# A change to a kernel

A Trainium2 kernel in raw Bass. Each change is traced through the code before it is run; then its result is given, and at the end why.

## The inputs

From the reference program:

~~~python
D_MODEL = 1024
BATCH = 1
SEQ = 512
DEPTH = 2
GRID_W = 64
HA = 8
DA = 64
QB = 128
T5_BUCKETS = 32
T5_MAX_DIST = 128
HB = 16
DB = D_MODEL // HB
NA_ROWS = 8
NA_COLS = 16
D_FF = 2816
PLE_DIM = 256
EPS = 1e-6
kernel_name = "hybrid_diffattn_natten_macaron_encoder"
_drawn_inputs = setup_inputs
def setup_inputs(seed: int = 0) -> dict:
    key = jax.random.key(seed)
    ks = jax.random.split(key, 24)
    n_a = (DEPTH + 1) // 2
    n_b = DEPTH // 2
    f32 = jnp.float32
    nrm = lambda k, shape, s: (jax.random.normal(k, shape, f32) * s)
    return {
        "x": nrm(ks[0], (BATCH, SEQ, D_MODEL), 1.0),
        "p": nrm(ks[1], (DEPTH, BATCH, SEQ, PLE_DIM), 1.0),
        "norm_gains": 1.0 + nrm(ks[2], (DEPTH, 4, D_MODEL), 0.02),
        "w_ffn_in": nrm(ks[3], (DEPTH, 2, D_MODEL, 2 * D_FF), D_MODEL ** -0.5),
        "w_ffn_out": nrm(ks[4], (DEPTH, 2, D_FF, D_MODEL), D_FF ** -0.5),
        "t5_table": nrm(ks[5], (T5_BUCKETS, HA), 0.1),
        "a_w_qkv": nrm(ks[6], (n_a, D_MODEL, 3 * D_MODEL), D_MODEL ** -0.5),
        "a_w_o": nrm(ks[7], (n_a, HA * 2 * DA, D_MODEL), D_MODEL ** -0.5),
        "a_q_gain": 1.0 + nrm(ks[8], (n_a, DA), 0.02),
        "a_k_gain": 1.0 + nrm(ks[9], (n_a, DA), 0.02),
        "a_lambda": nrm(ks[10], (n_a, 4, DA), 0.1),
        "a_subln_gain": 1.0 + nrm(ks[11], (n_a, 2 * DA), 0.02),
        "b_w_qkv": nrm(ks[12], (n_b, D_MODEL, 3 * D_MODEL), D_MODEL ** -0.5),
        "b_w_o": nrm(ks[13], (n_b, HB * DB, D_MODEL), D_MODEL ** -0.5),
        "b_q_gain": 1.0 + nrm(ks[14], (n_b, DB), 0.02),
        "b_k_gain": 1.0 + nrm(ks[15], (n_b, DB), 0.02),
        "b_rpb": nrm(ks[16], (n_b, HB, 2 * NA_ROWS - 1, 2 * NA_COLS - 1), 0.1),
        "w_ple_gate": nrm(ks[17], (DEPTH, D_MODEL, D_MODEL), D_MODEL ** -0.5),
        "b_ple_gate": nrm(ks[18], (DEPTH, D_MODEL), 0.01),
        "w_ple_proj": nrm(ks[19], (DEPTH, PLE_DIM, D_MODEL), PLE_DIM ** -0.5),
    }
def setup_inputs(seed=0):
    import zlib
    import numpy as np
    out = dict(_drawn_inputs(seed))
    spreads = {}
    factors = {'a_q_gain': 5.059,
     'a_k_gain': 4.429,
     'a_subln_gain': 4.496,
     'b_q_gain': 8.0,
     'b_k_gain': 8.0,
     'b_rpb': 20.034,
     'b_ple_gate': 38.0}
    for name, (base, spread) in spreads.items():
        noise = np.random.default_rng([zlib.crc32(name.encode()), seed]).standard_normal(out[name].shape)
        drawn = base * np.exp(spread * noise) if base else spread * noise
        out[name] = __import__('jax').numpy.asarray(drawn.astype(out[name].dtype))
    for name, factor in factors.items():
        out[name] = (out[name] * factor).astype(out[name].dtype)
    return out
~~~

## The kernel

This version passes the check below. Parts that the changes do not touch are left out, as marked.

~~~python
import math
from contextlib import ExitStack
import numpy as np
import concourse.bass as bass
from concourse import mybir
F32 = mybir.dt.float32
F32R = mybir.dt.float32r
ALU = mybir.AluOpType
ACT = mybir.ActivationFunctionType
P = 128
DEPTH = 2
D = 1024
S = 512
FF = 2816
PLE = 256
EPS = 1e-6
GRID_W = 64
ROWS = S // GRID_W
NA_COLS = 16
T5_BUCKETS = 32
T5_MAX_DIST = 128
HA = 8
DH = 64
HB = 16
DT = D // P
FT = FF // P
PT = PLE // P
# ... lines 28 to 38 stand in the diff
BIAS_TYPE = [0, 1, 1, 2]
V_STARTS_A = [0, P, 2 * P, 3 * P]
V_STARTS_B = [0, P, 64, 192, 320, 256, 384]
V_OF_BLOCK = [(0, 1), (2, 3), (3, 4), (5, 6)]
RELCOLS = 2 * NA_COLS - 1
RELROWS = 2 * ROWS - 1
ZM_COLS = 47
ZM_PITCH = 16 * ZM_COLS * ROWS + 128
ZU_PITCH = 16 * RELCOLS * ROWS
REL = 2 * S
# ... lines 49 to 60 left out
FIRST = {}
# ... lines 62 to 65 left out
def trunk(nc, ins, out):
    base = (nc.sbuf_base + 31) // 32 * 32
    with ExitStack() as ctx:
        def sem(name):
            return ctx.enter_context(nc.semaphore(name))
        top = [base]
        def place(name, shape, dt, at=None):
            cur = top if at is None else at
            t = nc.alloc_sbuf_tensor_at(name, shape, dt, offset=cur[0])
            cur[0] += -(-int(np.prod(shape[1:])) * 4 // 32) * 32
            return t
# ... lines 77 to 82 left out
        inv_rms = place("inv_rms", (P, S), F32)
        sum_sq = place("sum_sq", (P, S), F32)
        square = [place(f"square{i}", (P, S), F32) for i in range(2)]
        consts = place("consts", (P, 3 * P), F32)
        ident, ones, head_ones = consts[:, 0:P], consts[:, P:2 * P], consts[:, 2 * P:3 * P]
        gains = place("gains", (P, DEPTH * 4 * DT), F32)
        gate_bias = place("gate_bias", (P, DEPTH * DT), F32)
        head_gains = place("head_gains", (P, 8), F32)
        eps = place("eps", (P, 2), F32)
        lam = place("lam", (P, 8), F32)
# ... lines 93 to 97 left out
        shared = top[0]
        c = [shared]
        act_hi = place("act_hi", (P, FT, S), F32R, c)
        act_lo = place("act_lo", (P, FT, S), F32R, c)
        g_buf = [place(f"g_buf{i}", (P, S), F32, c) for i in range(2)]
        u_buf = [place(f"u_buf{i}", (P, S), F32, c) for i in range(2)]
# ... lines 104 to 112 stand in the diff
        qk_hi = place("qk_hi", (P, 2, 2, S), F32R, c)
        qk_lo = place("qk_lo", (P, 2, 2, S), F32R, c)
        at_hi = place("at_hi", (P, NQ, S), F32R, c)
        at_lo = place("at_lo", (P, NQ, S), F32R, c)
# ... lines 117 to 126 left out
        ends.append(c[0])
        c = [mid]
        vB_hi = place("vB_hi", (P, 7, P), F32R, c)
        vB_lo = place("vB_lo", (P, 7, P), F32R, c)
# ... lines 131 to 137 stand in the diff
        ends.append(c[0])
        c = [shared + (FT - 2) * S * 4]
        one_hot = place("one_hot", (T5_BUCKETS, REL), F32, c)
# ... lines 141 to 146 stand in the diff
        t5_rows = nc.dram_tensor("t5_rows", [HA, P * REL], F32, kind="Internal").ap()
        rel_m_rows = nc.dram_tensor("rel_m_rows", [ROWS, HB, ZM_PITCH], F32, kind="Internal").ap()
        rel_u_rows = nc.dram_tensor("rel_u_rows", [ROWS, HB, ZU_PITCH], F32, kind="Internal").ap()
# ... lines 150 to 156 stand in the diff
        chunk_done = sem("chunk_done")
        eps_set = sem("eps_set")
        lam_step = sem("lam_step")
        lam_exp = sem("lam_exp")
        t5_product = sem("t5_product")
        t5_copied = sem("t5_copied")
        rel_set = sem("rel_set")
        rel_in = sem("rel_in")
        rows_stored = sem("rows_stored")
# ... lines 166 to 172 left out
        rms_ready = sem("rms_ready")
        inv_ready = sem("inv_ready")
# ... lines 175 to 180 left out
        p_in = sem("p_in")
        p_hi_ready = sem("p_hi_ready")
        p_lo_ready = sem("p_lo_ready")
# ... lines 184 to 187 left out
        h_turned = sem("h_turned")
        out_stored = sem("out_stored")
        masks_set = sem("masks_set")
        NORM = {}
# ... lines 192 to 194 left out
        def split_hi(act, n, shift=0, whole=False):
            if n >= CHUNKS:
                return
            s, size = n % RING, SLOT if whole else BLOCKS[n] * P
            k = n // RING + 1
            rounds = shift // RING if isinstance(shift, int) else None
            turn = (k + rounds) * 16 if rounds is not None else k * 16 + shift * (16 // RING)
            act.wait_ge(w_in[s], turn)
            if n >= RING:
                act.wait_ge(chunk_done, n - RING + 1 + shift)
            act.copy(w_hi[s][:, 0:size], w_raw[s][:, 0:size]).then_inc(hi_ready, 1)
# ... lines 206 to 214 left out
        def norm_act_high(act, nu, m):
            act.activation(x_hi[:, m, :], h[:, m, :], ACT.Identity,
                           scale=gains[:, nu * DT + m:nu * DT + m + 1]).then_inc(xh_ready, 1)
        def norm_act_square(act, nu, m):
            if nu * DT + m >= 2:
                act.wait_ge(sq_added, nu * DT + m - 1)
            act.activation(square[m % 2][:], h[:, m, :], ACT.Square).then_inc(sq_ready, 1)
        def norm_act(act, nu, m):
# ... lines 223 to 231 stand in the diff
            dve.scalar_tensor_tensor(out=x_lo[:, m, :], in0=h[:, m, :],
                                     scalar=gains[:, n:n + 1],
                                     in1=x_hi[:, m, :].bitcast(F32),
                                     op0=ALU.mult, op1=ALU.subtract).then_inc(xl_ready, 1)
        def norm_dve_add(dve, nu, m):
            n = nu * DT + m
            if m == 0:
                dve.memset(sum_sq[:], 0.0).then_inc(sum_zero, 1)
                dve.wait_ge(sum_zero, nu + 1)
            else:
                dve.wait_ge(sq_added, n)
            dve.wait_ge(sq_ready, n + 1)
            dve.tensor_tensor(sum_sq[:], sum_sq[:], square[m % 2][:], ALU.add).then_inc(sq_added, 1)
        def norm_dve(dve, nu, m):
# ... lines 246 to 254 stand in the diff
            pe.wait_ge(sq_added, DT * (nu + 1))
            pe.matmul(ps[:, B_SUM, :], ones, sum_sq[:], start=True, stop=True).then_inc(sq_summed, 1)
        def ffn_in_pe(pe, l, j):
            n0, f = FIRST["in", l, j], 2 * l + j
            nu = NORM[l, 2 * j]
            def pair(s, n, p, first):
                for part, b0 in ((0, B_MAIN), (1, B_SIDE)):
                    slot = (2 * s + part) % RING
                    pe.wait_ge(lo_ready, n + part + 1)
                    if not (first and f == 0):
                        pe.wait_ge(g_scaled if part == 0 else u_scaled, p - 1)
                    for k in range(DT):
                        if first and part == 0:
                            pe.wait_ge(xl_ready, nu * DT + k + 1)
                        mm = block(pe, ps[:, b0 + s, :], slot, k, x_hi[:, k, :], x_lo[:, k, :],
                                   k == 0, k == DT - 1)
                    mm.then_inc(chunk_done, 1)
# ... lines 272 to 278 left out
        def ffn_in_act(act, l, j):
            n0, f = FIRST["in", l, j], 2 * l + j
            def pair(s, i, n, shift, p, ahead):
                if ahead:
                    split_hi(act, n + 4, shift)
                act.wait_ge(g_scaled, p + 1)
                act.activation(g_buf[s][:], g_buf[s][:], ACT.Silu).then_inc(silu_ready, 1)
                if ahead:
                    split_hi(act, n + 5, shift)
                act.wait_ge(prod_ready, p + 1)
                act.copy(act_hi[:, i, :], u_buf[s][:]).then_inc(act_hi_ready, 1)
            if f > 0:
# ... lines 291 to 298 stand in the diff
            if f == 0:
# ... lines 300 to 314 stand in the diff
                dve.tensor_scalar(head_gains[:, g:g + 1], head_gains[:, g:g + 1], f, None,
                                  ALU.mult).then_inc(eps_set, 1)
            dve.wait_ge(eps_set, 4)
            for i in range(2):
                dve.tensor_tensor_reduce(out=lam_in[:, 2 * i * DH:(2 * i + 1) * DH],
                                         in0=lam_in[:, 2 * i * DH:(2 * i + 1) * DH],
                                         in1=lam_in[:, (2 * i + 1) * DH:(2 * i + 2) * DH],
                                         scale=1.0, scalar=0.0, op0=ALU.mult, op1=ALU.add,
                                         accum_out=lam[:, i:i + 1]).then_inc(lam_step, 1)
# ... lines 324 to 331 left out
        def ffn_in_dve(dve, l, j):
            n0, f = FIRST["in", l, j], 2 * l + j
            def pair(s, n, p, i):
                dve.wait_ge(chunk_done, n + 1)
                dve.tensor_tensor(g_buf[s][:], ps[:, B_MAIN + s, :], inv_rms[:],
                                  ALU.mult).then_inc(g_scaled, 1)
                dve.wait_ge(chunk_done, n + 2)
                dve.tensor_tensor(u_buf[s][:], ps[:, B_SIDE + s, :], inv_rms[:],
                                  ALU.mult).then_inc(u_scaled, 1)
                dve.wait_ge(silu_ready, p + 1)
                dve.wait_ge(u_scaled, p + 1)
                dve.tensor_tensor(u_buf[s][:], g_buf[s][:], u_buf[s][:],
                                  ALU.mult).then_inc(prod_ready, 1)
                dve.wait_ge(act_hi_ready, p + 1)
                dve.tensor_tensor(act_lo[:, i, :], u_buf[s][:], act_hi[:, i, :].bitcast(F32),
                                  ALU.subtract).then_inc(act_lo_ready, 1)
# ... lines 348 to 355 left out
        def ffn_out_pe(pe, l, j):
            n0, f = FIRST["out", l, j], 2 * l + j
            def tile(par, n, freed, first):
                for q in range(4):
                    pe.wait_ge(lo_ready, n + q + 1)
                    if first:
                        pe.wait_ge(act_lo_ready, f * FT + OUT_CUTS[q + 1])
                    if q == 0 and freed is not None:
                        pe.wait_ge(h_new, freed)
                    for b in range(OUT_CUTS[q + 1] - OUT_CUTS[q]):
                        k = OUT_CUTS[q] + b
                        mm = block(pe, ps[:, B_OUT + par, :], q, b, act_hi[:, k, :],
                                   act_lo[:, k, :], k == 0, k == FT - 1)
                    mm.then_inc(chunk_done, 1)
            h0 = h_count[l, "ffn", j]
            if f == 0:
                pe.wait_ge(t5_copied, 2)
            tile(0, n0, None, True)
            tile(1, n0 + 4, None, False)
            with pe.Fori(1, DT // 2) as r:
                for par in range(2):
                    tile(par, r * 8 + (n0 + 4 * par), r * 2 + (h0 + par - 1), False)
        def ffn_out_act(act, l, j):
            n0, h0 = FIRST["out", l, j], h_count[l, "ffn", j]
            for m in range(DT):
                for q in range(4):
# ... lines 382 to 387 stand in the diff
                dve.scalar_tensor_tensor(out=h[:, m, :], in0=ps[:, banks[m], :],
                                         scalar=factor, in1=h[:, m, :],
# ... lines 390 to 395 stand in the diff
        O_PARTS = (1, 4)
        def wo_block(pe, l, m, k):
            return block(pe, ps[:, WO_BANK[m], :], m % RING, k, o_hi[:, k, :], o_lo[:, k, :],
# ... lines 399 to 407 stand in the diff
                    if m == 0:
                        pe.wait_ge(x["o_lo_ready"], WO_DEEP * O_PARTS[l])
                    if m < 2:
                        pe.wait_ge(x["proj_taken"], 3 * DT - 1 + m)
                    if WO_BANK[m] == B_SIDE + 1:
# ... lines 413 to 446 stand in the diff
            for m in range(DT):
                par = m % 2
                for q in range(2):
                    pe.wait_ge(lo_ready, n0 + 2 * m + q + 1)
                    if m >= 2 and q == 0:
                        pe.wait_ge(t_ready, l * DT + m - 1)
                    for b in range(half):
                        k = q * half + b
                        s = (2 * m + q) % RING
                        if k < DT:
                            if m == 0:
                                pe.wait_ge(xl_ready, nu * DT + k + 1)
                            mm = block(pe, ps[:, B_MAIN + par, :], s, b, x_hi[:, k, :],
                                       x_lo[:, k, :], k == 0, k == DT - 1)
                        else:
                            e = k - DT
                            if m == 0 and e == 0:
                                pe.wait_ge(p_lo_ready, l + 1)
                            mm = block(pe, ps[:, B_SIDE + par, :], s, b, p_hi[:, e, :],
                                       p_lo[:, e, :], e == 0, e == PT - 1)
                    mm.then_inc(chunk_done, 1)
                if m == 0:
                    norm_pe(pe, nu)
        def gate_act(act, l):
            n0 = FIRST["gate", l, 0]
            def turn_tokens(m):
                act.wait_ge(h_out_ready, l * DT + m + 1)
                act.copy(h[:, m, :].rearrange("p (c r) -> p c r", r=ROWS),
                         h_out[:, m, :].rearrange("p (r c) -> p c r", r=ROWS)
                         ).then_inc(h_turned, 1)
# ... lines 477 to 530 stand in the diff
                     "head_newton", "qk_normed", "qk_hi_ready", "qk_lo_ready", "s_done", "s_biased", "max_ready",
                     "exp_ready", "sum_inv", "sum_lam", "minus_ready", "a_ready", "t_done",
                     "at_hi_ready", "at_lo_ready", "pv_done", "o_copied", "o_sq", "o_summed",
                     "o_ln", "o_exp", "o_normed", "o_hi_ready", "o_lo_ready", "vt_done",
                     "v_hi_ready", "v_lo_ready", "bias_in"]
            X.append({n: (sem(f"{n}_{'AB'[l]}") if n != "bias_in" else
                          [sem(f"bias_in{i}_{'AB'[l]}") for i in range(2)]) for n in names})
        def is_step(t, n):
            return isinstance(t, int) and t == n
        def attn_pe(pe, l, t, par, proj, attn, prev):
# ... lines 541 to 544 left out
            nu = NORM[l, 1]
            first, last = is_step(t, -1), is_step(t, DT - 1)
            T1 = t + 1
            def segment(i):
# ... lines 549 to 552 left out
                for blk in range(SEG_CUTS[i], SEG_CUTS[i + 1]):
# ... lines 554 to 556 left out
                    if b == 0:
                        pe.wait_ge(lo_ready, T1 * 4 + (n0 + q + 1))
                    if k == 0 and not (first and w < 2):
                        pe.wait_ge(x["proj_taken"], T1 * 3 + (w - 1))
                    if first and w == 0:
                        pe.wait_ge(xl_ready, nu * DT + k + 1)
                    mm = block(pe, dst, q, b, x_hi[:, k, :], x_lo[:, k, :], k == 0, k == DT - 1)
                    if blk in (DT - 1, 2 * DT - 1):
                        mm.then_inc(x["proj_done"], 1)
                    if b == QKV_CHUNK - 1:
                        mm.then_inc(chunk_done, 1)
                    if first and blk == DT:
                        norm_pe(pe, nu)
            def scores(i):
# ... lines 571 to 576 left out
                k0, nk = (0, S) if A else (WINDOW[i], BW)
                for step, (q, k) in enumerate(((qk_hi, qk_hi), (qk_hi, qk_lo), (qk_lo, qk_hi))):
                    for c in range(2):
                        rows = slice(c * DH, (c + 1) * DH)
                        mm = pe.matmul(ps[:, B_OUT + c, 0:nk], q[rows, par, 0, i * P:(i + 1) * P],
# ... lines 582 to 584 left out
            def turn(T, i):
# ... lines 586 to 590 left out
                for k in range(4):
                    if A:
                        src = s_buf[i % 2][:, 0, k * P:(k + 1) * P]
                    else:
                        src = s_buf[i % 2][:, k % 2, (k // 2) * P:(k // 2 + 1) * P]
                    mm = pe.transpose(ps[:, B_SUM, k * P:(k + 1) * P], src, ident)
                mm.then_inc(x["t_done"], 1)
            def values_a():
                pe.wait_ge(x["at_lo_ready"], t * 4)
                for k in range(4):
                    mm = triple(pe, ps[:, B_LAST, :], v_hi[:, k, :], v_lo[:, k, :],
                                at_hi[:, k, :], at_lo[:, k, :], k == 0, k == 3)
                mm.then_inc(x["pv_done"], 1)
            def values_b(T, i):
                pe.wait_ge(x["at_lo_ready"], T * 4 + (i + 1))
                if i == 0 and not is_step(T, 0):
                    pe.wait_ge(x["o_lo_ready"], T * 4 - 2)
# ... lines 608 to 610 left out
                for kt in range(2):
                    vt = V_OF_BLOCK[i][kt]
                    mm = triple(pe, ps[:, b, (i % 2) * BW:(i % 2 + 1) * BW],
# ... lines 614 to 616 left out
                if i % 2 == 1:
                    mm.then_inc(x["pv_done"], 1)
            def turn_values():
# ... lines 620 to 623 left out
                for k, st in enumerate(starts):
                    b, kk = (B_SUM, k) if k < 4 else (B_LAST, k - 4)
                    if k == 4 and prev:
                        pe.wait_ge(x["o_lo_ready"], t * 4 - 2)
                    mm = pe.transpose(ps[:, b, kk * P:(kk + 1) * P], v_buf[:, st:st + P], ident)
                    if k == 3 or k == len(starts) - 1:
                        mm.then_inc(x["vt_done"], 1)
            def head_sums(w):
# ... lines 632 to 634 left out
                if w == 0 and prev and not A:
                    pe.wait_ge(x["o_lo_ready"], t * 4)
                pe.matmul(ps[:, B_SIDE + w, :], head_ones, qk_sq[:, w, :], start=True,
                          stop=True).then_inc(x["head_summed"], 1)
            segment(0)
            scores(0)
            if prev:
                turn(t - 1, 3)
# ... lines 643 to 660 stand in the diff
            if attn:
                turn(t, 0)
                head_sums(0)
            scores(2)
# ... lines 665 to 680 left out
        def attn_act(act, l, t, par, proj, attn, prev, shift=0, t_rep=None):
# ... lines 682 to 700 left out
            def turned_hi(T, i):
                act.wait_ge(x["t_done"], T * 4 + (i + 1))
                if A:
                    dst = at_hi[:, :, i * P:(i + 1) * P]
                    src = ps[:, B_SUM, :].rearrange("p (k q) -> p k q", k=4)
                else:
                    dst, src = at_hi[:, i, :], ps[:, B_SUM, :]
                act.copy(dst, src).then_inc(x["at_hi_ready"], 1)
            def output_b(T, half):
                act.wait_ge(x["pv_done"], T * 2 + (half + 1))
                b = B_LAST if half == 0 else B_SIDE
                for c in range(2):
                    rows = slice(c * DH, (c + 1) * DH)
                    src = ps[rows, b, :].rearrange("p (i c q) -> p i c q", i=2, c=2)[:, :, c, :]
                    dst = o_hi[rows, T, half * BW:(half + 1) * BW].rearrange(
                        "p (i q) -> p i q", i=2)
                    act.copy(dst, src).then_inc(x["o_hi_ready"], 1)
# ... lines 718 to 722 left out
            def head_rsqrt(w):
# ... lines 724 to 730 left out
                act.activation(qk_sq[:, w, :], qk_sq[:, w, :], ACT.Exp, scale=-0.5
                               ).then_inc(x["head_exp"], 1)
                act.wait_ge(x["head_exp"], n)
                act.activation(qk_y2[:, w, :], qk_sq[:, w, :], ACT.Square
                               ).then_inc(x["head_y2"], 1)
            def qk_high(w):
                if proj:
                    act.wait_ge(x["qk_normed"], T1 * 2 + w + 1)
                    act.copy(qk_hi[:, 1 - par, w, :], qk_buf[:, w, :]
                             ).then_inc(x["qk_hi_ready"], 1)
# ... lines 741 to 747 stand in the diff
            if prev:
                turned_hi(t - 1, 3)
            exps(0)
            head_square(0)
            weights(1)
            if prev and A:
                act.wait_ge(x["pv_done"], t)
                act.copy(sum_sq[:], ps[:, B_LAST, :]).then_inc(x["o_copied"], 1)
                act.wait_ge(x["o_copied"], t)
                act.activation(square[0][:], sum_sq[:], ACT.Square).then_inc(x["o_sq"], 1)
# ... lines 758 to 798 left out
        def attn_dve(dve, l, t, par, proj, attn, prev):
# ... lines 800 to 805 left out
            def bias_max(i):
# ... lines 807 to 812 left out
                for c in range(2):
                    if A:
                        src = ps[:, B_OUT + c, :]
# ... lines 816 to 818 left out
                    else:
                        src = ps[:, B_OUT + c, 0:BW]
# ... lines 821 to 944 left out
            if prev and A:
                dve.wait_ge(x["o_hi_ready"], t)
                dve.tensor_tensor(o_lo[:, t - 1, :], sum_sq[:], o_hi[:, t - 1, :].bitcast(F32),
                                  ALU.subtract).then_inc(x["o_lo_ready"], 1)
# ... lines 949 to 966 left out
        def attention(step, eng, l):
            step(eng, l, -1, 1, True, False, False)
            step(eng, l, 0, 0, True, True, False)
            with eng.Fori(0, DT // 2 - 1) as r:
# ... lines 971 to 974 left out
        blk = ctx.enter_context(nc.Block())
        @blk.sync
        def _(sp):
            def stream(n, shift, src):
                s, size = n % RING, BLOCKS[n] * P
# ... lines 980 to 994 stand in the diff
            def bias_a(t, par):
                sp.dma_start(biasA[par][:],
                             t5_rows[t, P - 1:P - 1 + P * (REL - 1)].rearrange(
                                 "(p m) -> p m", m=REL - 1)[:, 0:A_BIAS]
                             ).then_inc(X[0]["bias_in"][par], 16)
            def bias_b(t, par):
                def rows(src, width, start, c0, n):
                    pitch = width * ROWS
                    a = c0 * pitch + start
                    q = pitch - ROWS
# ... lines 1005 to 1019 left out
            def stream_qkv(l):
                n0, w, x = FIRST["qkv", l, 0], ins[f"w_qkv_{l}"], X[l]
                load = (bias_a, bias_b)[l]
                for t in range(2):
# ... lines 1024 to 1026 left out
                    if t == 0:
                        sp.wait_ge(chunk_done, n0)
                        if l == 1:
                            sp.wait_ge(masks_set, 4)
                    load(t, t)
                with sp.Fori(1, DT // 2) as r:
                    for par in range(2):
                        for s in range(RING):
                            stream(n0 + s, r * 2 * RING + par * RING,
                                   w[r * 2 + par, :, s * QKV_CHUNK * P:(s + 1) * QKV_CHUNK * P])
                        sp.wait_ge(x["s_biased"], r * 16 + (par * 8 - 8))
                        load(r * 2 + par, par)
            def stream_rest(l):
                n0, w = FIRST["wo", l, 0], ins[f"w_o_{l}"]
                with sp.Fori(0, DT // RING) as r:
                    for s in range(RING):
                        stream(n0 + s, r * RING, w[r * RING + s])
# ... lines 1044 to 1054 stand in the diff
                stream_in(l, 0)
                stream_out(l, 0)
                if l == 0:
                    sp.wait_ge(rows_stored, 16 * 3)
                stream_qkv(l)
# ... lines 1060 to 1063 left out
            for m in range(DT):
                sp.wait_ge(h_out_ready, DT * (DEPTH - 1) + m + 1)
                sp.dma_start(out[:, m, :], h_out[:, m, :]).then_inc(out_stored, 16)
            sp.wait_ge(out_stored, 16 * DT)
        @blk.gpsimd
        def _(pool):
            def low(n, shift=0):
                s, size = n % RING, BLOCKS[n] * P
                pool.wait_ge(hi_ready, n + 1 + shift)
                pool.tensor_tensor(w_lo[s][:, 0:size], w_raw[s][:, 0:size],
                                   w_hi[s][:, 0:size].bitcast(F32),
                                   ALU.subtract).then_inc(lo_ready, 1)
            for ph in PHASES:
                n0 = FIRST[ph[:3]]
                with pool.Fori(0, len(ph[3]) // RING) as r:
                    for s in range(RING):
# ... lines 1080 to 1113 stand in the diff
                ffn_in_act(act, l, 0)
                ffn_out_act(act, l, 0)
                step = attn_act
                step(act, l, -1, 1, True, False, False)
                step(act, l, 0, 0, True, True, False)
                with act.Fori(0, DT // 2 - 1) as r:
# ... lines 1120 to 1125 left out
                ffn_out_act(act, l, 1)
                gate_act(act, l)
        @blk.vector
        def _(dve):
# ... lines 1130 to 1144 stand in the diff
                residual_dve(dve, NORM[l, 1], lambda m: n(("out", l, 0), m, 4),
                             h_count[l, "ffn", 0], 0.5, [B_OUT, B_OUT + 1] * (DT // 2))
                if l == 1:
                    dve.wait_ge(chunk_done, FIRST["qkv", l, 0])
# ... lines 1149 to 1152 left out
                residual_dve(dve, NORM[l, 2], lambda m: n(("wo", l, 0), m, 1),
                             h_count[l, "wo", 0], 1.0, WO_BANK)
# ... lines 1155 to 1159 left out
        def _(pe):
            pe.wait_ge(t5_in, 32)
            for i in range(2):
                mm = pe.matmul(ps[0:HA, B_OUT + i, :], t5_sb[:], one_hot[:, i * S:(i + 1) * S],
                               start=True, stop=True)
            mm.then_inc(t5_product, 1)
# ... lines 1166 to 1174 left out
def t5_one_hot():
    rel = np.arange(-(S - 1), S)
    half = T5_BUCKETS // 2
# ... lines 1178 to 1225 left out
    arrays, ins = {}, {}
    for name, a in data.items():
        arrays[f"in_{name}"] = a
        ins[name] = nc.dram_tensor(f"in_{name}", a.shape, mybir.dt.from_np(a.dtype),
                                   kind="ExternalInput").ap()
# ... lines 1231 to 1236 left out
~~~

## The check

Each version is built for the chip and then run in the instruction-level simulator with its race detector on. The run must end, and the outputs must be finite and agree with the reference within bounds. A version can fail by a data race, a semaphore race, a deadlock, NaN or inf, wrong values, a read of memory that it has not written, or a refusal by the build. The simulator fills memory that was never written with NaN and refuses most reads of bytes that still belong to an earlier tile.

## Change 1, to the kernel above

~~~diff
--- before.py
+++ after.py
@@ -28,11 +28,13 @@
 NQ = S // P
 BW = 2 * P
 RING = 4
+X_TILES = 2
 SLOT = DT * P
 OUT_CUTS = (0, 6, 12, 17, 22)
 QKV_BLOCKS = 3 * DT
 QKV_CHUNK = QKV_BLOCKS // 4
 GATE_BLOCKS = DT + PT
+P_TILE = 4
 MASKED = -1e30
 LAMBDA_INIT = 0.8 - 0.6 * math.exp(0.0)
 WINDOW = [0, P // 2, P + P // 2, 2 * P]
@@ -104,9 +106,13 @@
         ends = [c[0]]
         c = [shared]
         h_out = place("h_out", (P, DT, S), F32, c)
-        p_raw = place("p_raw", (P, PT, S), F32, c)
+        z_buf = [place(f"z_buf{i}", (P, S), F32, c) for i in range(2)]
+        t_buf = [place(f"t_buf{i}", (P, S), F32, c) for i in range(2)]
+        p_raw = place("p_raw", (P, PT, S), F32, [ends[0]])
+        c = [shared + 2 * FT * S * 4]
         p_hi = place("p_hi", (P, PT, S), F32R, c)
         p_lo = place("p_lo", (P, PT, S), F32R, c)
+        ends[0] += PT * S * 4
         c = [shared]
         o_hi = place("o_hi", (P, DT, S), F32R, c)
         o_lo = place("o_lo", (P, DT, S), F32R, c)
@@ -131,7 +137,7 @@
         sB = [place(f"sB{i}", (P, 2, BW), F32, c) for i in range(2)]
         biasB = [place(f"biasB{i}", (P, 2, 3, BW), F32, c) for i in range(2)]
         ends.append(c[0])
-        c = [max(ends[0], shared)]
+        c = [shared + (2 * FT + 4) * S * 4]
         rel_m = place("rel_m", (P, ZM_COLS, ROWS), F32, c)
         rel_u = place("rel_u", (P, RELCOLS, ROWS), F32, c)
         lam_in = place("lam_in", (P, 4 * DH), F32, c)
@@ -141,6 +147,7 @@
         c = [shared + (2 * FT - 2) * S * 4]
         t5_line = place("t5_line", (HA, REL), F32, c)
         t5_sb = place("t5_sb", (T5_BUCKETS, HA), F32, [ends[-1]])
+        ends[-1] += HA * 4
         assert max(ends) + 32 <= nc.sbuf_usable_end, (max(ends), nc.sbuf_usable_end)
         ps = ctx.enter_context(nc.psum_tensor("ps", [P, 8, S], F32))
         B_MAIN, B_SIDE, B_OUT, B_SUM, B_LAST = 0, 2, 4, 6, 7
@@ -150,7 +157,7 @@
         consts_in = sem("consts_in")
         gains_in = sem("gains_in")
         t5_in = sem("t5_in")
-        x_in = [sem(f"x_in{m}") for m in range(DT)]
+        x_in = [sem(f"x_in{m}") for m in range(DT // X_TILES)]
         w_in = [sem(f"w_in{s}") for s in range(RING)]
         hi_ready = sem("hi_ready")
         lo_ready = sem("lo_ready")
@@ -223,9 +230,15 @@
             norm_act_high(act, nu, m)
             norm_act_square(act, nu, m)
         def norm_act_end(act, nu):
+            act.preload_act_table_set("natural_log_exp_and_others")
             act.wait_ge(sq_summed, nu + 1)
-            act.activation(square[0][:], ps[:, B_SUM, :], ACT.Sqrt, scale=1.0 / D,
+            act.activation(square[0][:], ps[:, B_SUM, :], ACT.Ln, scale=1.0 / D,
                            bias=eps[:, 0:1]).then_inc(rms_ready, 1)
+            act.wait_ge(rms_ready, 3 * nu + 1)
+            act.activation(square[0][:], square[0][:], ACT.Exp, scale=-0.5
+                           ).then_inc(rms_ready, 1)
+            act.wait_ge(rms_ready, 3 * nu + 2)
+            act.activation(square[1][:], square[0][:], ACT.Square).then_inc(rms_ready, 1)
         def norm_dve_low(dve, nu, m):
             n = nu * DT + m
             dve.wait_ge(xh_ready, n + 1)
@@ -246,9 +259,17 @@
             norm_dve_low(dve, nu, m)
             norm_dve_add(dve, nu, m)
         def norm_dve_end(dve, nu):
-            dve.wait_ge(rms_ready, nu + 1)
-            dve.reciprocal(inv_rms[:], square[0][:]).then_inc(inv_ready, 1)
-            dve.wait_ge(inv_ready, nu + 1)
+            dve.wait_ge(rms_ready, 3 * nu + 3)
+            dve.scalar_tensor_tensor(out=square[1][:], in0=ps[:, B_SUM, :], scalar=D * EPS,
+                                     in1=square[1][:], op0=ALU.add, op1=ALU.mult
+                                     ).then_inc(inv_ready, 1)
+            dve.wait_ge(inv_ready, 3 * nu + 1)
+            dve.tensor_scalar(square[1][:], square[1][:], -0.5 / D, 1.5, ALU.mult, ALU.add
+                              ).then_inc(inv_ready, 1)
+            dve.wait_ge(inv_ready, 3 * nu + 2)
+            dve.tensor_tensor(inv_rms[:], square[0][:], square[1][:], ALU.mult
+                              ).then_inc(inv_ready, 1)
+            dve.wait_ge(inv_ready, 3 * nu + 3)
         def norm_pe(pe, nu):
             if nu == 0:
                 pe.wait_ge(consts_in, CONSTS)
@@ -291,8 +312,7 @@
                 split_hi(act, n0 + 2)
                 split_hi(act, n0 + 3)
             norm_act_end(act, NORM[l, 2 * j])
-            if f == 0:
-                setup_act(act)
+            act.preload_act_table_set("silu_and_others")
             with act.Fori(0, FT // 2 - 1) as r:
                 for s in range(2):
                     pair(s, r * 2 + s, n0 + 2 * s, r * 4, r * 2 + (f * FT + s), True)
@@ -300,15 +320,6 @@
                 act.wait_ge(rows_stored, 16 * 3)
             for i in (FT - 2, FT - 1):
                 pair(i % 2, i, n0 + 2 * i, 0, f * FT + i, i < FT - 1)
-        def setup_act(act):
-            act.wait_ge(rel_in, 16 * 2 * ROWS)
-            act.dma_start(rel_m_rows[:, :, 0:16 * ZM_COLS * ROWS].rearrange(
-                "r h (c x) -> (r h) c x", c=16),
-                rel_m[:].rearrange("p a b -> p (a b)").rearrange("p (o x) -> p o x", o=1)
-                .to_broadcast((P, 16, ZM_COLS * ROWS))).then_inc(rows_stored, 16)
-            act.dma_start(rel_u_rows.rearrange("r h (c x) -> (r h) c x", c=16),
-                          rel_u[:].rearrange("p a b -> p (a b)").rearrange("p (o x) -> p o x", o=1)
-                          .to_broadcast((P, 16, RELCOLS * ROWS))).then_inc(rows_stored, 16)
         def setup_dve(dve):
             dve.wait_ge(consts_in, CONSTS)
             for g, f in ((0, DH ** -0.5), (2, DH ** -0.5), (4, 1.0 - LAMBDA_INIT)):
@@ -382,6 +393,9 @@
                     split_hi(act, n0 + 4 * m + 2 + q)
                 act.wait_ge(h_new, h0 + m + 1)
                 norm_act(act, NORM[l, 2 * j + 1], m)
+                if j == 1 and m == P_TILE:
+                    act.wait_ge(p_in, 16 * (l + 1))
+                    act.copy(p_hi[:], p_raw[:]).then_inc(p_hi_ready, 1)
         def residual_dve(dve, nu, n_done, h0, factor, banks):
             for m in range(DT):
                 dve.wait_ge(chunk_done, n_done(m))
@@ -390,6 +404,10 @@
                                          op0=ALU.mult, op1=ALU.add).then_inc(h_new, 1)
                 dve.wait_ge(h_new, h0 + m + 1)
                 norm_dve(dve, nu, m)
+                if nu % 4 == 3 and m == P_TILE:
+                    dve.wait_ge(p_hi_ready, nu // 4 + 1)
+                    dve.tensor_tensor(p_lo[:], p_raw[:], p_hi[:].bitcast(F32),
+                                      ALU.subtract).then_inc(p_lo_ready, 1)
         WO_BANK = [0, 1, 3, 4, 5, 4, 5, 4]
         WO_EARLY = 3
         WO_DEEP = DT - 2
@@ -399,9 +417,7 @@
                          k == 0, k == DT - 1)
         def wo_early(pe, l, i):
             n0, x = FIRST["wo", l, 0], X[l]
-            total = WO_EARLY * WO_DEEP
-            for blk in range(SEG_CUTS[i] * total // QKV_BLOCKS,
-                             SEG_CUTS[i + 1] * total // QKV_BLOCKS):
+            for blk in range(WO_CUTS[i], WO_CUTS[i + 1]):
                 m, k = divmod(blk, WO_DEEP)
                 if k == 0:
                     pe.wait_ge(lo_ready, n0 + m + 1)
@@ -413,34 +429,39 @@
                         pe.wait_ge(x["head_newton"], 6 * DT)
                 wo_block(pe, l, m, k)
         def wo_fill(pe, l):
-            n0, x = FIRST["wo", l, 0], X[l]
-            pe.wait_ge(x["o_lo_ready"], (DT - 1) * O_PARTS[l])
+            pe.wait_ge(X[l]["o_lo_ready"], (DT - 1) * O_PARTS[l])
             for m in range(WO_EARLY):
                 wo_block(pe, l, m, DT - 2)
+        def wo_next(pe, l, k0, k1):
+            if k0 == 0:
+                pe.wait_ge(lo_ready, FIRST["wo", l, 0] + WO_EARLY + 1)
+                pe.wait_ge(X[l]["s_biased"], 8 * DT)
+            for k in range(k0, k1):
+                wo_block(pe, l, WO_EARLY, k)
         def wo_pe(pe, l):
             n0, h0, x = FIRST["wo", l, 0], h_count[l, "wo", 0], X[l]
-            if l == 1:
-                wo_fill(pe, l)
-            for m in range(WO_EARLY, DT):
+            wo_next(pe, l, 2, DT - 2)
+            pe.wait_ge(x["o_lo_ready"], DT * O_PARTS[l])
+            for m in range(WO_EARLY):
+                wo_block(pe, l, m, DT - 1).then_inc(chunk_done, 1)
+            wo_next(pe, l, DT - 2, DT - 1)
+            wo_block(pe, l, WO_EARLY, DT - 1).then_inc(chunk_done, 1)
+            for m in range(WO_EARLY + 1, DT):
                 pe.wait_ge(lo_ready, n0 + m + 1)
-                if m in (WO_EARLY, WO_EARLY + 1):
-                    pe.wait_ge(x["s_biased"], 8 * DT)
-                else:
+                if m > WO_EARLY + 1:
                     pe.wait_ge(h_new, h0 + m - 1)
-                for k in range(DT - 1):
-                    wo_block(pe, l, m, k)
-                if m == WO_EARLY:
-                    pe.wait_ge(x["o_lo_ready"], DT * O_PARTS[l])
-                    for e in range(WO_EARLY):
-                        wo_block(pe, l, e, DT - 1).then_inc(chunk_done, 1)
-                wo_block(pe, l, m, DT - 1).then_inc(chunk_done, 1)
+                for k in range(DT):
+                    mm = wo_block(pe, l, m, k)
+                mm.then_inc(chunk_done, 1)
         def wo_act(act, l):
             n0, h0 = FIRST["wo", l, 0], h_count[l, "wo", 0]
+            for m in range(WO_EARLY):
+                split_hi(act, n0 + m + RING)
             for m in range(DT):
-                if m + RING < DT + 2:
-                    split_hi(act, n0 + m + RING)
                 act.wait_ge(h_new, h0 + m + 1)
                 norm_act(act, NORM[l, 2], m)
+                if m + RING + WO_EARLY < DT + 2:
+                    split_hi(act, n0 + m + RING + WO_EARLY)
         def gate_pe(pe, l):
             n0, nu = FIRST["gate", l, 0], NORM[l, 3]
             half = GATE_BLOCKS // 2
@@ -477,54 +498,55 @@
                 act.wait_ge(h_turned, l * DT + m + 1)
                 norm_act_square(act, NORM[l + 1, 0], m)
             split_hi(act, n0 + 2)
-            act.wait_ge(p_in, 16 * (l + 1))
-            act.copy(p_hi[:], p_raw[:]).then_inc(p_hi_ready, 1)
+            split_hi(act, n0 + 3)
+            norm_act_end(act, NORM[l, 3])
             for m in range(DT):
-                if m > 0:
-                    split_hi(act, n0 + 2 * m + 2)
-                split_hi(act, n0 + 2 * m + 3)
-                if m == 0:
-                    norm_act_end(act, NORM[l, 3])
+                if m < DT - 1:
+                    split_hi(act, n0 + 2 * m + 4)
+                    split_hi(act, n0 + 2 * m + 5)
+                elif l + 1 < DEPTH:
+                    act.wait_ge(chunk_done, n0 + 2 * DT)
+                    norm_act_high(act, NORM[l + 1, 0], 0)
                 act.wait_ge(z_ready, l * DT + m + 1)
-                act.activation(g_buf[m % 2][:], g_buf[m % 2][:], ACT.Sigmoid,
+                act.activation(z_buf[m % 2][:], z_buf[m % 2][:], ACT.Sigmoid,
                                bias=gate_bias[:, l * DT + m:l * DT + m + 1]).then_inc(sig_ready, 1)
-                if m > 0 and l + 1 < DEPTH:
+                if 0 < m < DT - 1 and l + 1 < DEPTH:
                     turn_tokens(m - 1)
             if l + 1 < DEPTH:
-                turn_tokens(DT - 1)
-                act.wait_ge(chunk_done, n0 + 2 * DT)
-                for m in range(DT):
+                for m in range(1, DT):
+                    if m in (2, 4):
+                        turn_tokens(DT - 2 + (m == 4))
                     norm_act_high(act, NORM[l + 1, 0], m)
         def gate_dve(dve, l):
             n0 = FIRST["gate", l, 0]
-            dve.wait_ge(p_hi_ready, l + 1)
-            dve.tensor_tensor(p_lo[:], p_raw[:], p_hi[:].bitcast(F32),
-                              ALU.subtract).then_inc(p_lo_ready, 1)
             norm_dve_end(dve, NORM[l, 3])
             for m in range(DT):
                 i, par = l * DT + m + 1, m % 2
                 dve.wait_ge(chunk_done, n0 + 2 * m + 2)
-                dve.tensor_tensor(g_buf[par][:], ps[:, B_MAIN + par, :], inv_rms[:],
+                dve.tensor_tensor(z_buf[par][:], ps[:, B_MAIN + par, :], inv_rms[:],
                                   ALU.mult).then_inc(z_ready, 1)
+                if m == DT - 1 and l + 1 < DEPTH:
+                    norm_dve_low(dve, NORM[l + 1, 0], 0)
                 dve.wait_ge(sig_ready, i)
-                dve.tensor_tensor(u_buf[par][:], ps[:, B_SIDE + par, :], g_buf[par][:],
+                dve.tensor_tensor(t_buf[par][:], ps[:, B_SIDE + par, :], z_buf[par][:],
                                   ALU.mult).then_inc(t_ready, 1)
                 dve.wait_ge(t_ready, i)
-                dve.tensor_tensor(h_out[:, m, :], h[:, m, :], u_buf[par][:],
+                dve.tensor_tensor(h_out[:, m, :], h[:, m, :], t_buf[par][:],
                                   ALU.add).then_inc(h_out_ready, 1)
-                if m > 0 and l + 1 < DEPTH:
-                    norm_dve_add(dve, NORM[l + 1, 0], m - 1)
+                if 1 < m and l + 1 < DEPTH:
+                    norm_dve_add(dve, NORM[l + 1, 0], m - 2)
             if l + 1 < DEPTH:
-                for m in range(DT):
-                    dve.wait_ge(h_turned, l * DT + m + 1)
+                for m in range(1, DT):
                     norm_dve_low(dve, NORM[l + 1, 0], m)
-                norm_dve_add(dve, NORM[l + 1, 0], DT - 1)
+                    if m in (4, 6):
+                        norm_dve_add(dve, NORM[l + 1, 0], DT - 2 + (m == 6))
         h_count, count = {}, 0
         for l in range(DEPTH):
             for key in (("ffn", 0), ("wo", 0), ("ffn", 1)):
                 h_count[(l, *key)] = count
                 count += DT
-        SEG_CUTS = (0, 5, 9, 13, 16, 18, 21, QKV_BLOCKS)
+        SEG_CUTS = (0, 5, 9, 13, 16, 19, 22, QKV_BLOCKS)
+        WO_CUTS = (0, 2, 4, 6, 9, 10, 13, WO_EARLY * WO_DEEP)
         X = []
         for l in range(DEPTH):
             names = ["proj_done", "proj_taken", "head_sq", "head_summed", "head_ln", "head_exp", "head_y2",
@@ -643,18 +665,20 @@
                 if not A:
                     values_b(t - 1, 2)
             segment(1)
+            if is_step(t, DT):
+                wo_fill(pe, l)
             if prev:
                 if A:
                     values_a()
                 else:
                     values_b(t - 1, 3)
+            if is_step(t, DT):
+                wo_next(pe, l, 0, 2)
             if attn:
                 turn_values()
             scores(1)
             segment(2)
             if prev and A:
-                if is_step(t, DT):
-                    wo_fill(pe, l)
                 pe.wait_ge(x["o_sq"], t)
                 pe.matmul(ps[:, B_LAST, :], ones, square[0][:], start=True,
                           stop=True).then_inc(x["o_summed"], 1)
@@ -741,7 +765,6 @@
             weights(0)
             if is_step(t, -1):
                 norm_act_end(act, NORM[l, 1])
-                act.preload_act_table_set("natural_log_exp_and_others")
                 if A:
                     act.wait_ge(lam_step, 2)
                     act.activation(lam[:, 2:4], lam[:, 0:2], ACT.Exp).then_inc(lam_exp, 1)
@@ -980,15 +1003,56 @@
                 if n >= RING:
                     sp.wait_ge(lo_ready, n - RING + 1 + shift)
                 sp.dma_start(w_raw[s][:, 0:size], src).then_inc(w_in[s], 16)
+            def t5_out():
+                sp.wait_ge(t5_copied, 2)
+                sp.dma_start(t5_rows.rearrange("h (p m) -> h p m", p=P),
+                             t5_line[:].rearrange("h (o m) -> h o m", o=1).to_broadcast(
+                                 (HA, P, REL))).then_inc(rows_stored, 16)
+            def rel_load():
+                sp.wait_ge(rel_set, 1)
+                for r in range(ROWS):
+                    src = ins["rpb"][:, :, ROWS - 1 - r:2 * ROWS - 1 - r]
+                    sp.dma_start(rel_m[r * HB:(r + 1) * HB, 15:31, :], src[:, 7:23, :]
+                                 ).then_inc(rel_in, 16)
+                    sp.dma_start(rel_u[r * HB:(r + 1) * HB, :, :], src).then_inc(rel_in, 16)
+            def rel_m_out():
+                sp.wait_ge(rel_in, 16 * 2 * ROWS)
+                sp.dma_start(rel_m_rows[:, :, 0:16 * ZM_COLS * ROWS].rearrange(
+                    "r h (c x) -> (r h) c x", c=16),
+                    rel_m[:].rearrange("p a b -> p (a b)").rearrange("p (o x) -> p o x", o=1)
+                    .to_broadcast((P, 16, ZM_COLS * ROWS))).then_inc(rows_stored, 16)
+            def rel_u_out():
+                sp.dma_start(rel_u_rows.rearrange("r h (c x) -> (r h) c x", c=16),
+                             rel_u[:].rearrange("p a b -> p (a b)").rearrange(
+                                 "p (o x) -> p o x", o=1)
+                             .to_broadcast((P, 16, RELCOLS * ROWS))).then_inc(rows_stored, 16)
+            SET_UP = (t5_out, rel_load, rel_m_out, rel_u_out)
             def stream_in(l, j):
                 n0, w = FIRST["in", l, j], ins[f"w_in_{l}{j}"]
                 for s in range(RING):
                     stream(n0 + s, 0, w[s])
-                with sp.Fori(1, 2 * FT // RING) as r:
+                    if (l, j, s) == (0, 0, 0):
+                        sp.dma_start(t5_sb[:], ins["t5"]).then_inc(t5_in, 16)
+                        sp.dma_start(one_hot[:], ins["one_hot"]).then_inc(t5_in, 16)
+                if (l, j) == (0, 0):
+                    sp.dma_start(consts[:], ins["consts"]).then_inc(consts_in, 16)
+                    sp.dma_start(gate_bias[:], ins["gate_bias"]).then_inc(consts_in, 16)
+                    sp.dma_start(head_gains[:, 0:5], ins["head_gains"]).then_inc(consts_in, 16)
+                    sp.dma_start(lam_in[:], ins["lam"].to_broadcast((P, 4 * DH))
+                                 ).then_inc(consts_in, 16)
+                if (l, j) == (0, 0):
+                    for r in range(1, 1 + len(SET_UP)):
+                        for s in range(RING):
+                            stream(n0 + RING * r + s, 0, w[r * RING + s])
+                        SET_UP[r - 1]()
+                with sp.Fori(1 + (len(SET_UP) if (l, j) == (0, 0) else 0), 2 * FT // RING) as r:
                     for s in range(RING):
-                        stream(n0 + RING + s, (r - 1) * RING, w[r * RING + s])
+                        stream(n0 + s, r * RING, w[r * RING + s])
             def stream_out(l, j):
                 n0, w = FIRST["out", l, j], ins[f"w_out_{l}{j}"]
+                if j == 1:
+                    sp.wait_ge(chunk_done, FIRST["in", l, 1] + 1)
+                    sp.dma_start(p_raw[:], ins[f"p_{l}"]).then_inc(p_in, 16)
                 with sp.Fori(0, DT) as r:
                     for s in range(RING):
                         stream(n0 + s, r * RING, w[r, :, OUT_CUTS[s] * P:OUT_CUTS[s + 1] * P])
@@ -1044,11 +1108,7 @@
             def stream_gate(l):
                 n0, w = FIRST["gate", l, 0], ins[f"w_gate_{l}"]
                 half = GATE_BLOCKS // 2 * P
-                for s in range(RING):
-                    stream(n0 + s, 0, w[s // 2, :, (s % 2) * half:(s % 2 + 1) * half])
-                sp.wait_ge(chunk_done, n0)
-                sp.dma_start(p_raw[:], ins[f"p_{l}"]).then_inc(p_in, 16)
-                with sp.Fori(1, DT // 2) as r:
+                with sp.Fori(0, DT // 2) as r:
                     for s in range(RING):
                         stream(n0 + s, r * RING, w[r * 2 + s // 2, :, (s % 2) * half:(s % 2 + 1) * half])
             for l in range(DEPTH):
@@ -1080,34 +1140,20 @@
                         low(n0 + s, r * RING)
         @blk.scalar
         def _(act):
-            act.dma_start(t5_sb[:], ins["t5"]).then_inc(t5_in, 16)
-            act.dma_start(one_hot[:], ins["one_hot"]).then_inc(t5_in, 16)
             act.dma_start(gains[:], ins["gains"]).then_inc(gains_in, 16)
-            for m in range(DT):
-                act.dma_start(h[:, m, :], ins["x"][:, m, :]).then_inc(x_in[m], 16)
-            act.dma_start(consts[:], ins["consts"]).then_inc(consts_in, 16)
-            act.dma_start(gate_bias[:], ins["gate_bias"]).then_inc(consts_in, 16)
-            act.dma_start(head_gains[:, 0:5], ins["head_gains"]).then_inc(consts_in, 16)
-            act.dma_start(lam_in[:], ins["lam"].to_broadcast((P, 4 * DH))).then_inc(consts_in, 16)
+            for m in range(0, DT, X_TILES):
+                act.dma_start(h[:, m:m + X_TILES, :], ins["x"][:, m:m + X_TILES, :]
+                              ).then_inc(x_in[m // X_TILES], 16)
             act.wait_ge(gains_in, 16)
-            for m in range(DT):
-                act.wait_ge(x_in[m], 16)
-                norm_act_high(act, 0, m)
-                if m < 3:
-                    split_hi(act, m)
+            for m in range(DT + 2):
+                if m < DT:
+                    act.wait_ge(x_in[m // X_TILES], 16)
+                    norm_act_high(act, 0, m)
+                if m < 2 or m == 4:
+                    split_hi(act, min(m, 2))
+                if m >= 2:
+                    norm_act_square(act, 0, m - 2)
             split_hi(act, 3)
-            for m in range(DT):
-                norm_act_square(act, 0, m)
-            act.wait_ge(rel_set, 1)
-            for r in range(ROWS):
-                src = ins["rpb"][:, :, ROWS - 1 - r:2 * ROWS - 1 - r]
-                act.dma_start(rel_m[r * HB:(r + 1) * HB, 15:31, :], src[:, 7:23, :]
-                              ).then_inc(rel_in, 16)
-                act.dma_start(rel_u[r * HB:(r + 1) * HB, :, :], src).then_inc(rel_in, 16)
-            act.wait_ge(t5_copied, 2)
-            act.dma_start(t5_rows.rearrange("h (p m) -> h p m", p=P),
-                          t5_line[:].rearrange("h (o m) -> h o m", o=1).to_broadcast(
-                              (HA, P, REL))).then_inc(rows_stored, 16)
             act.wait_ge(eps_set, 1)
             act.wait_ge(consts_in, CONSTS)
             for l in range(DEPTH):
@@ -1130,15 +1176,16 @@
             dve.memset(eps[:], EPS).then_inc(eps_set, 1)
             dve.memset(rel_m[:], MASKED).then_inc(rel_set, 1)
             dve.wait_ge(gains_in, 16)
-            for m in range(DT):
-                dve.wait_ge(x_in[m], 16)
-                norm_dve_low(dve, 0, m)
+            for m in range(DT + 2):
+                if m < DT:
+                    dve.wait_ge(x_in[m // X_TILES], 16)
+                    norm_dve_low(dve, 0, m)
+                if m >= 2:
+                    norm_dve_add(dve, 0, m - 2)
             dve.wait_ge(t5_product, 1)
             for i in range(2):
                 dve.tensor_copy(t5_line[:, i * S:(i + 1) * S], ps[0:HA, B_OUT + i, :]
                                 ).then_inc(t5_copied, 1)
-            for m in range(DT):
-                norm_dve_add(dve, 0, m)
             for l in range(DEPTH):
                 n = lambda key, m, per: FIRST[key] + per * (m + 1)
                 ffn_in_dve(dve, l, 0)
~~~

### Trace

1. Hunks in order.
 - Constants `X_TILES = 2` and `P_TILE = 4`.
 - `z_buf` and `t_buf` placed after `h_out`; `p_raw` at old `ends[0]`; `p_hi`/`p_lo` at `shared + 2 * FT * S * 4`; `rel_m` base rewritten; `ends[-1]` grown for `t5_sb`.
 - `x_in` cut to 4 semaphores.
 - `norm_act_end`/`norm_dve_end`: Ln, Exp, Square and a Newton step; `rms_ready` and `inv_ready` now 3 per norm; `square[0]`, `square[1]` and bank `B_SUM` read.
 - `setup_act` removed; its DMAs go to SP.
 - `p_hi` and `p_lo` made inside the second `ffn_out` at m = 4.
 - `wo_*` reordered with `WO_CUTS`; `gate_*` reordered; `SEG_CUTS` changed; `wo_fill` and `wo_next` moved in `attn_pe`.
 - SP: `SET_UP` functions, a partly unrolled `stream_in`, `p_raw` loaded in `stream_out`, `stream_gate` as one loop.
 - Scalar and vector start-up loops merged.

2. Space for `p`. `p_hi` begins where `act_hi` and `act_lo` end, so it covers `g_buf0` and `g_buf1`; `p_lo` covers `u_buf0` and `u_buf1`. Does the FFN still read those when ACT writes `p_hi`? The write follows `act.wait_ge(h_new, h0 + m + 1)` with m = 4. That `h_new` follows `chunk_done` of `ffn_out`, whose first tile waited `act_lo_ready` for all 22 tiles. The last readers are therefore done. `p_raw` lies past `u_buf1`, over `rel_m`, `rel_u` and `lam_in`; its DMA waits `chunk_done, FIRST["in", l, 1] + 1`, long after those were consumed. The order holds.

3. New norm. `norm_dve_end` waits `rms_ready, 3 * nu + 3`, after the ACT Square, and only then reads `ps[:, B_SUM, :]`, so ACT and DVE do not meet in that bank. One input is PSUM and one is SBUF, which the Trainium skill's PSUM page allows (at most one PSUM tensor input). Arithmetic: y = exp(-0.5 ln(sum/D + eps)), then (sum + D·EPS)·y², times -0.5/D, plus 1.5, times y. That is the right Newton step. Could the next `norm_act_square` overwrite `square` while DVE still reads it? In the FFN and the gate, ACT first waits an `h_new` or `h_out_ready` that DVE raises after `norm_dve_end`. This closes.

4. Start-up loops. At m = 2 ACT does high(2), square(0); DVE does low(2), add(0). At m = 4 ACT does high(4), split 2, square(2), which waits `sq_added` 1, raised by add(0). At m = 9 there is only square(7) and add(7). No cycle is seen. `x_in[m // 2]` receives one DMA of 16 for two tiles, which matches.

5. Set-up on SP. `t5_out` waits `t5_copied` 2; DVE raises it after its eight adds and `t5_product`. PE needs `t5_in` 32, issued right after chunk 0. `rel_m_out` waits 16·2·8 = 256, the sixteen loads of `rel_load`. `rows_stored` reaches 48 from three stores. No wait hangs here.

6. `stream_in` for (0, 0). `stream` has `s, size = n % RING, BLOCKS[n] * P`, then

 `if n >= RING:` / `sp.wait_ge(lo_ready, n - RING + 1 + shift)`.

 The test uses the Python integer n alone and not the shift. The old loop passed `n0 + RING + s` with `(r - 1) * RING`, so n was at least 4 and the wait was always emitted. The new loop passes `stream(n0 + s, r * RING, w[r * RING + s])`. What is n0 for (0, 0)? The `FIRST` table is left out, but ACT's start-up splits chunks 0, 1, 2 and 3 outright, and `ffn_in_act` leaves out its own first splits when f is 0, so `FIRST["in", 0, 0]` is 0.

7. The trips by hand.
 - Chunks 0 to 3: n < 4, no wait, rightly.
 - Unrolled r = 1 to 4: n = 4 to 19, shift 0. Chunk 16 waits `lo_ready` 13, chunk 19 waits 16. Right.
 - The loop runs r = 5 to 10, since `2 * FT // RING` is 11. Trip r = 5, s = 0: n = 0, so `n >= RING` is false and no wait is emitted. The DMA for chunk 20 into `w_raw[0]` is issued at once. It needed `lo_ready` 17, the end of the reads of chunk 16.
 - A middle trip, r = 7, s = 2: n = 2, again no wait; chunk 30 goes into `w_raw[2]`.
 - The last trip, r = 10, s = 3: n = 3; chunk 43 goes into `w_raw[3]`, no wait.
 
 So 24 weight DMAs follow each other freely over four slots.

8. Does anything else order them? Between chunk 16 and chunk 20 SP has the waits for chunks 17 to 19 (`lo_ready` 14 to 16) and `rel_u_out`, which has no wait. SP never waits for chunk 16's own DMA in `w_in[0]`. Chunk 16's write of `w_raw[0]` and chunk 20's write are thus unordered; the Trainium skill's DMA page says that two DMAs on the same queue are not ordered in completion. ACT's `act.copy(w_hi[s]..., w_raw[s]...)` and the pool's subtract of chunk 16 also read `w_raw[0]` unordered against chunk 20's write. From r = 6 chunks 20 and 24 write the same slot with nothing between them. Could the loop's back-edge help? It orders SP's own issue, not DMA completion or the readers.

9. Consequences. `w_in[0]` is also raised by several DMAs in flight, so ACT's wait for one chunk's turn may be met by parts of two transfers: a semaphore race beside the memory race. Run on, ACT would split chunks already overwritten by later ones, so the FFN's weights would be wrong. Both come from the same missing wait.

10. The other loops. `stream_in` with (l, j) other than (0, 0) has n0 above 4, so `n0 + s` keeps its wait: n - 4 + 1 + 4r, the same number as before. `stream_gate` from r = 0 also has large n0 and keeps its wait. Only the first FFN is hit.

11. `wo`. `WO_CUTS` ends at 18 = 3·6, as before. `wo_next` covers m = 3 with k 0 to 1, then 2 to 5, 6, 7, each once; m = 4 to 7 run whole. `wo_act` now splits chunks 4 to 6 first, then chunk m + 7 for m = 0 to 2, giving 7 to 9, the same set as before. The gate's splits run 2, 3, then 4 to 17 and miss none. `norm_dve_add` in the gate covers 0 to 5 in the loop and 6, 7 after. No count fails.

12. Weighing. The missing `lo_ready` wait is certain on every schedule, since the Python test removes it at build, and it is met in the first FFN. The reuse of `w_raw` by unordered DMA writes and reads is the first thing to surface; the `w_in` ambiguity is second, and wrong values would come only if neither were reported. The forecast is a data race on `w_raw`.

Verdict before the run: it fails with a data race (chance of passing: 4 in 100).

### Result

The version failed with a data race.

~~~text
RaceCondition: Single-core race (core 0)
WRITE(w_raw0_52) without proper synchronization with prior op WRITE(w_raw0_52) that updates w_in0 to 80, but this WRITE only waited on w_in0 >= 64. Both are SDMA packets (numbered per (queue, engine) ring, over the whole run, in the order their producers registered them): prior is packets on HWDGE queue of SP (qSPDynamicHW) engines 0,1,2,3,4,5,6,7,8,9,10,11,12,13,14,15 (#40 on engine 0); current is packets on HWDGE queue of SP (qSPDynamicHW) engines 0,1,2,3,4,5,6,7,8,9,10,11,12,13,14,15 (#45 on engine 0): same ring (engine 0), but no packet from #40 up to (not including) #45 carries DMB or WB, [cut]
Prior Instruction I-180 :  SP DMACopy wait:S[lo_ready]>=13 out=[dt.float32@w_raw0_52_set:[[1024, 128], [1, 1024]]] in=[dt.float32@in_w_in_00_set+2097152:[[1024, 128], [1, 1024]]] queue=qSPDynamicHW mode=Copy oob_is_err=True cce_op=AluOpType.bypass single_packet=False ant_dge_precooked=True  update:S[w_in0]+=16
Current Instruction I-199 :  SP DMACopy out=[dt.float32@w_raw0_52_set:[[1024, 128], [1, 1024]], R64[SP_bcreg0_lo:SP_bcreg0_hi]] in=[dt.float32@in_w_in_00_set:R[SP_tmp_197][[1024, 128], [1, 1024]], R64[SP_bcreg0_lo:SP_bcreg0_hi]] queue=qSPDynamicHW mode=Copy oob_is_err=True cce_op=AluOpType.bypass single_packet=False ant_dge_precooked=True  update:S[w_in0]+=16
~~~

## Trying a fix

Steps 6 to 8 found this. I-180 is chunk 16, with `lo_ready` 13, raising `w_in0` to 80; I-199 is chunk 20 at trip r = 5, without a wait. The repair restores `n0 + RING + s` with `(r - 1) * RING`, giving `lo_ready` 17.

~~~diff
--- before.py
+++ after.py
@@ -1048,5 +1048,5 @@
                 with sp.Fori(1 + (len(SET_UP) if (l, j) == (0, 0) else 0), 2 * FT // RING) as r:
                     for s in range(RING):
-                        stream(n0 + s, r * RING, w[r * RING + s])
+                        stream(n0 + RING + s, (r - 1) * RING, w[r * RING + s])
             def stream_out(l, j):
                 n0, w = FIRST["out", l, j], ins[f"w_out_{l}{j}"]
~~~

With n at least 4 the wait is emitted on every trip. Chunk 20 waits `lo_ready` 17 and chunk 43 waits 40, so each slot's earlier load and both its readers are finished. The source index and block sizes stay the same, and the other phases get the same counts. The remaining risk is a second fault in the moved `wo`, gate or `p_raw` code, part of which rests on left-out lines. Chance of passing: 84 in 100.

The patched version passed the check.

The run confirms the cure: the restored call emits the `lo_ready` wait on every trip, and the moved `wo`, gate and `p_raw` code showed no second fault in this check (the patched version was not run on a chip). The patch adds no more order than slot reuse needs and gives up nothing but the new form of one call. `SET_UP` and its unrolled trips stay. The printed lines show no other place to mend.

## Why change 1 failed

The rule is in `stream`: `if n >= RING:` is decided at build time from n alone, while the runtime shift enters only the count of `sp.wait_ge(lo_ready, n - RING + 1 + shift)`. Before the change the loop passed `n0 + RING + s`, so the guard held on every trip. A chip could be harmed: the Trainium skill's page "DMA: Bandwidth & Descriptors" says DMAs through one engine are not ordered, and the readers of chunk 16 are unordered too (not run).

The trace in hindsight. Steps 6 and 7 decided the case, and both hold. Step 6 inferred n0 = 0 because `FIRST` is left out; the missing wait in I-199 and the offset in I-180 settle it.

Step 3 left the attention phase's later use of `square[0]` unexamined; the patched version passed with that code as the change wrote it. The ambiguous `w_in[0]` wait and the wrong values of step 9 were not reported by any run; the patched version has neither from this cause, since its `lo_ready` wait is back.

To carry over. When a change moves a loop's offset between a build-time index and a runtime shift, check every guard that tests the index alone, with the smallest base: the sum may be equal while the wait is no longer emitted.
